# A change to a kernel

A Trainium2 kernel in Tile. Each change is traced through the code before it is run; then its result is given, and at the end why.

## The inputs

From the reference program:

~~~python
D_MODEL = 1024
BATCH = 1
SEQ = 1024
DEPTH = 1
MEM_LEN = 256
HEAD_DIM = 64
Q_BLOCK = 128
EPS = 1e-6
SB_HEADS = 8
SB_WIDTH = SB_HEADS * HEAD_DIM
DIL_CONFIG = ((128, 1), (512, 4), (2048, 16))
N_DIL_GROUPS = 3
DIL_HEADS_PER_GROUP = 4
DIL_HEADS = N_DIL_GROUPS * DIL_HEADS_PER_GROUP
DIL_WIDTH = DIL_HEADS * HEAD_DIM
DIL_OUT_WIDTH = DIL_HEADS_PER_GROUP * HEAD_DIM
DIL_STREAM_KEYS = 128
ALIBI_MAX_BIAS = 8.0
MEM_HEADS = 4
MEM_HEAD_DIM = 128
MEM_WIDTH = MEM_HEADS * MEM_HEAD_DIM
N_BRANCHES = 3
IN_WIDTH = 3 * SB_WIDTH + 3 * DIL_WIDTH + MEM_WIDTH
IN_SPLITS = (SB_WIDTH, 2 * SB_WIDTH, 3 * SB_WIDTH,
             3 * SB_WIDTH + DIL_WIDTH, 3 * SB_WIDTH + 2 * DIL_WIDTH, 3 * SB_WIDTH + 3 * DIL_WIDTH)
PEER_HEADS = 8
PEER_KEYS = 128
PEER_EXPERTS = PEER_KEYS * PEER_KEYS
PEER_TOPK = 16
PEER_QDIM = 256
PEER_HALF = PEER_QDIM // 2
PEER_CHUNK = 128
kernel_name = 'hybrid_sb_dilated_mem_peer_block'
_drawn_inputs = setup_inputs
def setup_inputs(seed: int = 0) -> dict:
    key = jax.random.key(seed)
    ks = jax.random.split(key, 24)
    D = D_MODEL
    def nrm(k, shape, scale):
        return jax.random.normal(k, shape, jnp.float32) * scale
    def gain(k, n):
        return 1.0 + 0.02 * jax.random.normal(k, (DEPTH, n), jnp.float32)
    return {
        'x': nrm(ks[0], (BATCH, SEQ, D), 1.0),
        'mem': nrm(ks[1], (BATCH, MEM_LEN, D), 1.0),
        'g_mix': gain(ks[2], D),
        'g_mem': gain(ks[3], D),
        'w_in': nrm(ks[4], (DEPTH, D, IN_WIDTH), D ** -0.5),
        'w_mem_kv': nrm(ks[5], (DEPTH, D, 2 * MEM_WIDTH), D ** -0.5),
        'g_q_dil': gain(ks[6], HEAD_DIM),
        'g_k_dil': gain(ks[7], HEAD_DIM),
        'g_q_mem': gain(ks[8], MEM_HEAD_DIM),
        'g_k_mem': gain(ks[9], MEM_HEAD_DIM),
        'w_o_sb': nrm(ks[10], (DEPTH, SB_WIDTH, D), SB_WIDTH ** -0.5),
        'w_o_dil': nrm(ks[11], (DEPTH, DIL_OUT_WIDTH, D), DIL_OUT_WIDTH ** -0.5),
        'w_o_mem': nrm(ks[12], (DEPTH, MEM_WIDTH, D), MEM_WIDTH ** -0.5),
        'w_gate': nrm(ks[13], (DEPTH, D, N_BRANCHES * D), D ** -0.5),
        'b_gate': nrm(ks[14], (DEPTH, N_BRANCHES * D), 0.02),
        'w_out': nrm(ks[15], (DEPTH, D, D), D ** -0.5),
        'g_ffn': gain(ks[16], D),
        'w_peer_q': nrm(ks[17], (DEPTH, D, PEER_HEADS * PEER_QDIM), D ** -0.5),
        'peer_subkeys': nrm(ks[18], (DEPTH, PEER_HEADS, 2, PEER_KEYS, PEER_HALF), PEER_HALF ** -0.5),
        'peer_u': nrm(ks[19], (DEPTH, PEER_EXPERTS, D), D ** -0.5),
        'peer_v': nrm(ks[20], (DEPTH, PEER_EXPERTS, D), (PEER_HEADS * PEER_TOPK) ** -0.5),
    }
def setup_inputs(seed=0):
    import zlib
    import numpy as np
    out = dict(_drawn_inputs(seed))
    spreads = {}
    factors = {'g_mix': 5.316,
     'g_mem': 8.0,
     'g_q_dil': 8.0,
     'g_k_dil': 8.0,
     'g_q_mem': 8.0,
     'g_k_mem': 8.0,
     'b_gate': 8.0,
     'g_ffn': 42.388}
    for name, (base, spread) in spreads.items():
        noise = np.random.default_rng([zlib.crc32(name.encode()), seed]).standard_normal(out[name].shape)
        drawn = base * np.exp(spread * noise) if base else spread * noise
        out[name] = __import__('jax').numpy.asarray(drawn.astype(out[name].dtype))
    for name, factor in factors.items():
        out[name] = (out[name] * factor).astype(out[name].dtype)
    return out
~~~

## The kernel

This version passes the check below. Parts that the changes do not touch are left out, as marked.

~~~python
from contextlib import ExitStack
import concourse.bass as bass
import concourse.tile as tile
from concourse import mybir
from concourse._compat import with_exitstack
F32 = mybir.dt.float32
BF = mybir.dt.bfloat16
I32 = mybir.dt.int32
U32 = mybir.dt.uint32
AF = mybir.ActivationFunctionType
OP = mybir.AluOpType
AX = mybir.AxisListType.X
PSUM = bass.MemoryType.PSUM
DRAM = bass.MemoryType.DRAM
D = 1024
T = 1024
NT = T // 128
KD = D // 128
MEM = 256
EPS = 1e-6
HUGE = 1e30
SLOPES = [2.0 ** (-8.0 * (i + 1) / 12.0) for i in range(12)]
DIL = ((1, 1), (4, 4), (16, 7))
NB_SB = 12
F32R = mybir.dt.float32r
MANUAL = dict(engines={mybir.EngineType.Activation, mybir.EngineType.Pool})
GROUPS = (2, 3, 3)
DENSE = (4, 6)
ND = len(DENSE)
PAUSE = 4
LAG = 1
RUN = 22
BW = 320.0, 430.0
SLOW = 1.38, 1.1
SUM_NS, ROW_BYTES = 520.0, 128 * 4096 + 12 * 1024.0
LEAST = 1500.0
SPLIT = (0,)
AHEAD = 2
UP, VP = 5, 8
SUMS = 4
LISTS = 1.0, 0.5, 0.65
FIRST = 31
VLAG, SLAG = 34, 37
GMAX = max(GROUPS)
NMAX = GMAX * 128
SUB = 2
NS = SUB * 128
QB = 8
SETS = {AF.Exp: "natural_log_exp_and_others", AF.Ln: "natural_log_exp_and_others",
        AF.Gelu: "gelu_and_others", AF.Tanh: "gelu_and_others"}
class Pipe:
    def __init__(self):
        self.items = []
    def tick(self):
        for it in list(self.items):
            f = it.pop(0)
            if f is not None:
                f()
            if not it:
                self.items.remove(it)
    def push(self, *parts):
        self.items.append(list(parts))
    def flush(self):
        while self.items:
            self.tick()
@with_exitstack
def block_kernel(ctx: ExitStack, tc: tile.TileContext, io):
    nc = tc.nc
    pool = lambda name, bufs, **kw: ctx.enter_context(tc.tile_pool(name=name, bufs=bufs, **kw))
# ... lines 70 to 79 left out
    iota = keep.tile([128, 128], F32, bufs=1)
    spread = keep.tile([128, QB, 32], BF, bufs=1)
    front = ctx.enter_context(ExitStack())
    pool = lambda name, bufs: front.enter_context(tc.tile_pool(name=name, bufs=bufs))
    const = pool("const", 1)
    wp = pool("wp", 4)
# ... lines 86 to 88 left out
    kvp = pool("kvp", 1)
    tmp = pool("tmp", 2)
    small = pool("small", 2)
    TD = ND * 128
# ... lines 93 to 95 left out
    def bank():
        return ps.tile([128, 512], F32, name="bank")
    def mm(out, lhsT, rhs, **kw):
        n = 1
        for d in rhs.shape[1:]:
            n *= d
        cost[0] += 4 * (n / 2.4 + 2.5) * out.shape[0] / 128
        nc.tensor.matmul(out, lhsT, rhs, **kw)
    def flip(out, in_):
        cost[0] += 120
        nc.tensor.transpose(out, in_, ident)
    def actf(out, in_, f, **kw):
        s = SETS.get(f)
        if s and table[0] != s:
            nc.scalar.preload_act_table_set(s)
            table[0] = s
        nc.scalar.activation(out, in_, f, **kw)
    nc.gpsimd.iota(iota, pattern=[[1, 128]], base=0, channel_multiplier=0,
                   allow_small_or_imprecise_dtypes=True)
    dmat = tmp.tile([128, 2, NS], F32, name="S", bufs=1)[:, 0, :128]
    nc.gpsimd.iota(dmat, pattern=[[1, 4], [4, 32]], base=0, channel_multiplier=0,
                   allow_small_or_imprecise_dtypes=True)
    rows = keep.tile([128, 4], F32, bufs=1)
    rint = keep.tile([128, 2], I32, bufs=1)
    nc.gpsimd.iota(rint[:, 0:1], pattern=[[0, 1]], base=0, channel_multiplier=1)
    nc.vector.tensor_scalar(rint[:, 1:2], rint[:, 0:1], 31, None, op0=OP.bitwise_and)
    nc.vector.tensor_scalar(rint[:, 0:1], rint[:, 0:1], 5, None, op0=OP.logical_shift_right)
    nc.vector.tensor_copy(rows[:, 0:2], rint)
    nc.vector.tensor_scalar(rows[:, 1:2], rows[:, 1:2], 4.0, None, op0=OP.mult)
    nc.vector.tensor_add(rows[:, 2:3], rows[:, 0:1], rows[:, 1:2])
    nc.vector.tensor_scalar(dmat, dmat, rows[:, 2:3], None, op0=OP.subtract)
    ident = keep.tile([128, 128], F32, bufs=1)
    nc.vector.tensor_scalar(ident, dmat, 0.0, None, op0=OP.is_equal)
    diagneg = const.tile([128, 128], F32)
    nc.vector.tensor_scalar(diagneg, dmat, 0.0, -HUGE, op0=OP.is_le, op1=OP.mult)
    ntri = const.tile([128, 128], F32)
    nc.vector.tensor_scalar(ntri, dmat, 0.0, -1.0, op0=OP.is_le, op1=OP.mult)
    eps = const.tile([128, 1], F32)
    nc.vector.memset(eps, EPS)
    none = const.tile([128, 1], F32)
    nc.vector.memset(none, -1.0)
    nones = none.to_broadcast([128, 128])
    ones = const.tile([128, 128], F32)
    nc.vector.memset(ones, 1.0)
    ones64 = const.tile([128, 128], F32)
    nc.vector.memset(ones64, 0.0)
    nc.vector.memset(ones64[0:64, 0:64], 1.0)
    nc.vector.memset(ones64[64:128, 64:128], 1.0)
    nc.vector.tensor_scalar(rows[:, 3:4], rows[:, 0:1], 8.0, None, op0=OP.mult)
    for j in range(QB):
        nc.vector.tensor_scalar(spread[:, j, :], iota[:, :32], rows[:, 3:4], float(j), op0=OP.subtract,
                                op1=OP.is_equal)
    gofs, gwid, gnum, o = [], [], [], 0
# ... lines 149 to 153 left out
    EW = max(o, 2 * NS, 2 * MEM)
    gaps = const.tile([128, o], F32)
    def gap_tables():
        d32 = tmp.tile([128, 32], F32, name="on")
        nc.vector.tensor_scalar(d32, iota[:, :32], 4.0, rows[:, 1:2], op0=OP.mult, op1=OP.subtract)
        for (dil, nb), o, w, num in zip(DIL, gofs, gwid, gnum):
            diff = dmat if dil == 1 else d32
            for bd in range(num):
                c = o + (num - 1 - bd) * w
                t = gaps[:, c:c + w]
                bad = tmp.tile([128, 128], F32, name="on")[:, :w]
                b2 = tmp.tile([128, 128], F32, name="onm")[:, :w]
# ... lines 166 to 169 left out
                if dil > 4:
                    gi = small.tile([128, 32], I32, name="gi")
# ... lines 172 to 176 left out
    vecs = const.tile([128, io["vecs"].shape[1]], F32)
    nc.scalar.dma_start(vecs, io["vecs"])
    g_mix, g_mem = vecs[:, 0:8], vecs[:, 8:16]
    b_gate = vecs[:, 16:40]
    gq_dil, gk_dil = vecs[:, 40:41], vecs[:, 41:42]
    gq_mem, gk_mem = vecs[:, 42:43], vecs[:, 43:44]
    g_ffn = vecs[:, 44:52]
    hb = const.tile([128, 24], F32)
    nc.vector.tensor_scalar(hb, b_gate, 0.5, None, op0=OP.mult)
    gs = const.tile([128, 2], F32)
    nc.vector.tensor_scalar(gs[:, 0:1], gq_dil, 0.125, None, op0=OP.mult)
    nc.vector.tensor_scalar(gs[:, 1:2], gq_mem, 128.0 ** -0.5, None, op0=OP.mult)
    qpad = const.tile([128, 6, NMAX], F32)
# ... lines 190 to 192 left out
    c_sbk = dram.tile([4, 128, T], F32, name="c_sbk")
    c_sbv = dram.tile([4, 128, NT, 128], F32, name="c_sbv")
    c_dk = dram.tile([6, 128, T], F32, name="c_dk")
    c_dv = dram.tile([2, 128, NT, 128], F32, name="c_dv")
    c_dvc = dram.tile([4, T // 4, 4, 128], F32, name="c_dvc")
    c_mem = dram.tile([128, 2048], F32, name="c_mem")
    xres = dram.tile([NT, 128, D], F32, name="xres")
    h2s = dram.tile([NT, 128, D], F32, name="h2s")
    h2d = dram.tile([ND, 128, KD, 128], F32, name="h2d")
    gd = dram.tile([TD // 32, 128, 128, 32], F32, name="gd")
    def count(ap):
        n = 4.0
        for d in ap.shape:
            n *= d
        moved[0] += n
    def load(out, src):
        count(out)
        nc.sync.dma_start(out, src)
    BR = ((0, 4), (4, 2), (6, 4))
# ... lines 212 to 238 left out
    def halves(hi, lo, src):
        actf(hi, src, AF.Copy)
        nc.vector.tensor_sub(lo, src, hi)
        return hi, lo
    def row_buffer(kind):
        return gat.tile([128, D], F32, name=kind, bufs=UP if kind == "u" else VP)
    def spare():
        return row_buffer("u").bitcast(F32R), row_buffer("v").bitcast(F32R)
    class Weights:
        def __init__(self, gidx):
            self.order = weight_order(gidx)
            self.ready = []
            self.ahead = 1 if gidx == 0 else 2
        def prepare(self):
            e = next(self.order, None)
            if e is None:
                return
            key, i, ks, split = e
            w = wp.tile([128, 8, 128], F32, name="w")
            w = w[:, :ks.stop - ks.start]
            load(w, io[key][i][:, ks])
            if split:
                w = halves(*(x.rearrange("p (k c) -> p k c", k=8) for x in spare()), w)
            self.ready.append((key, i, w))
        def __call__(self, key, i):
            while len(self.ready) <= self.ahead:
                n = len(self.ready)
                self.prepare()
                if len(self.ready) == n:
                    break
            k, j, w = self.ready.pop(0)
            assert (k, j) == (key, i), (k, j, key, i)
            return w
    def rstd_rows(ssq, n, dim):
        y = tmp.tile([128, NMAX], F32, name="rs")
        a = tmp.tile([128, NMAX], F32, name="sq")
        nc.vector.tensor_scalar(ssq, ssq, 1.0 / dim, EPS, op0=OP.mult, op1=OP.add)
        actf(y[:, :n], ssq, AF.Ln)
        actf(y[:, :n], y[:, :n], AF.Exp, scale=-0.5)
        actf(a[:, :n], y[:, :n], AF.Square)
        nc.vector.scalar_tensor_tensor(a[:, :n], a[:, :n], -0.5, ssq, op0=OP.mult, op1=OP.mult)
        nc.vector.scalar_tensor_tensor(y[:, :n], a[:, :n], 1.5, y[:, :n], op0=OP.add, op1=OP.mult)
        return y
    def norm_T(xT, n, gain, out, every=KD):
        p = bank()
        for k in range(KD):
            sq = tmp.tile([128, NMAX], F32, name="sq")
            actf(sq[:, :n], xT[:, k, :n], AF.Square)
            mm(p[:, :n], ones, sq[:, :n], start=k == 0, stop=k == KD - 1)
            if k % every == every - 1:
                yield
        if gain is None:
            nc.vector.tensor_copy(out[:, 0, :], rstd_rows(p[:, :n], n, D)[:, :n])
            nc.vector.tensor_mul(out[:, 1, :], out[:, 0, :], out[:, 0, :])
            yield
            return
        y = rstd_rows(p[:, :n], n, D)
        for k in range(KD):
            nc.vector.scalar_tensor_tensor(out[:, k, :n], xT[:, k, :n], gain[:, k:k + 1], y[:, :n],
                                           op0=OP.mult, op1=OP.mult)
        yield
    def proj_T(w, h, n):
        p = bank()
        if type(w) is tuple:
            wh, wl = w
            for k in range(KD):
                hh, hl = (x[:, k % 4, :n] for x in h[1][k // 4])
                mmr(p[:, :n], wh[:, k, :], hh, start=k == 0, stop=False)
                mmr(p[:, :n], wl[:, k, :], hh, start=False, stop=False)
                mmr(p[:, :n], wh[:, k, :], hl, start=False, stop=k == KD - 1)
            return p
        for piece, o, m in pieces(h[0], n):
            for k in range(KD):
                mm(p[:, o:o + m], w[:, k, :], piece[:, k], start=k == 0, stop=k == KD - 1)
        return p
    def pieces(h, n):
        if type(h) is not list:
            return [(h[:, :, :n], 0, n)]
        return [(t[:, :, :min(NS, n - x * NS)], x * NS, min(NS, n - x * NS)) for x, t in enumerate(h)]
    def both(gidx, h, n):
        if gidx not in SPLIT:
            return h, None
        parts = []
        for k in range(0, KD, 4):
            parts.append(tuple(x.rearrange("p (k n) -> p k n", k=4) for x in spare()))
            halves(*(x[:, :, :n] for x in parts[-1]), (h[0] if type(h) is list else h)[:, k:k + 4, :n])
        return h, parts
    def head_norm(p, n, dim, lhs, done, rows=None):
        sq = tmp.tile([128, NMAX], F32, name="sq")
        actf(sq[:, :n], p[:, :n], AF.Square)
        def part():
            q = bank()
            mm(q[:, :n], lhs, sq[:, :n], start=True, stop=True)
            if rows is not None:
                nc.vector.tensor_mul(q[:, :n], q[:, :n], rows[:, 1, :])
            y = rstd_rows(q[:, :n], n, dim)
            if rows is not None:
                nc.vector.tensor_mul(y[:, :n], y[:, :n], rows[:, 0, :])
            done(y)
        return part
    def proj_wide(weights, key, first, h, G):
        ps_ = [bank() for _ in range(G)]
        for kp in range(4):
            w = weights(key, first + kp)
            ws = [x.rearrange("p a b -> p (a b)").rearrange("p (k c) -> p k c", k=2)
                  for x in (w if type(w) is tuple else (w,))]
            for i in range(G):
                c = slice(i * 128, (i + 1) * 128)
                for x in range(2):
                    k = 2 * kp + x
                    if len(ws) == 2:
                        hh, hl = (y[:, k % 4, c] for y in h[1][k // 4])
                        mmr(ps_[i], hh, ws[0][:, x], start=k == 0, stop=False)
                        mmr(ps_[i], hh, ws[1][:, x], start=False, stop=False)
                        mmr(ps_[i], hl, ws[0][:, x], start=False, stop=k == KD - 1)
                    else:
                        mm(ps_[i], h[0][:, k, c], ws[0][:, x], start=k == 0, stop=k == KD - 1)
            yield ps_
    def proj_v(w, hT, G, v, j0):
        p = bank()
        for i in range(G):
            for k in range(KD):
                mm(p[:, i * 128:(i + 1) * 128], hT[0][:, k, i * 128:(i + 1) * 128], w[:, k, :],
                   start=k == 0, stop=k == KD - 1)
        actf(v[:, j0:j0 + G, :], p[:, :G * 128].rearrange("p (g c) -> p g c", g=G), AF.Copy)
    def memory_kv(pipe, weights, mh, rows, cols):
        kv = big.tile([128, 2048], F32, name="big")
        kTm = kv[:, :1024].rearrange("p (h m) -> p h m", h=4)
        vm = kv[:, 1024:].rearrange("p (m c) -> p m c", m=2)
        for h in range(4):
            p = proj_T(weights("w_kv", h), mh, MEM)
            def done(y, p=p, h=h):
                nc.vector.scalar_tensor_tensor(kTm[:, h, :], p[:, :MEM], gk_mem, y[:, :MEM],
                                               op0=OP.mult, op1=OP.mult)
            part = head_norm(p, MEM, 128, ones, done, rows)
            pipe.tick()
            pipe.push(part)
            yield
        for ps_ in proj_wide(weights, "w_mv", 0, mh, 2):
            pipe.tick()
            yield
        for m, p in enumerate(ps_):
            nc.vector.tensor_scalar(vm[:, m], p, cols[:, m:m + 1], None, op0=OP.mult)
        nc.scalar.dma_start(c_mem, kv)
    def subs(G):
        return [(i, min(SUB, G - i)) for i in range(0, G, SUB)]
    def stick_breaking(pipe, weights, hT, n0, G, oT):
        N = G * 128
        t0 = n0 * 128
        vnew = oT[:, 6:10, :].rearrange("p a n -> p (a n)")[:, :G * 512].rearrange("p (g c) -> p g c", g=G)
        for ps_ in proj_wide(weights, "w_sv", 0, hT, G):
            pipe.tick()
            yield
        for x, y in enumerate(ps_):
            actf(vnew[:, x], y, AF.Copy)
        for p in range(4):
            kv = big.tile([128, 2048], F32, name="big")
            kT = kv[:, :1024]
            v = kv[:, 1024:].rearrange("p (t c) -> p t c", t=NT)
            if n0:
                load(kT[:, :t0], c_sbk[p, :, :t0])
                load(v[:, :n0], c_sbv[p, :, :n0])
            q = qpad[:, 2 * (p % 3):2 * (p % 3) + 2]
            pq = proj_T(weights("w_in", p), hT, N)
            for s in range(2):
                r = slice(64 * s, 64 * s + 64)
                nc.vector.tensor_scalar(q[r, s, :N], pq[r, :N], 0.125, None, op0=OP.mult)
            pipe.tick()
            yield
            pk = proj_T(weights("w_in", 4 + p), hT, N)
            actf(kT[:, t0:t0 + N], pk[:, :N], AF.Copy)
            pipe.tick()
            yield
            if n0 + G < NT:
                nc.scalar.dma_start(c_sbk[p, :, t0:t0 + N], kT[:, t0:t0 + N])
                nc.scalar.dma_start(c_sbv[p, :, n0:n0 + G], vnew[:, :, p * 128:(p + 1) * 128])
            def vs(y, x, p=p, v=v):
                if y < n0:
                    return v[:, y, 64 * x:64 * x + 64]
                return vnew[:, y - n0, p * 128 + 64 * x:p * 128 + 64 * x + 64]
# ... lines 419 to 421 left out
    def stick_single(pipe, kT, v, q, n, out):
        S = tmp.tile([128, 2, NS], F32, name="S", bufs=1)[:, :, :128]
        box = {}
        for b in range(n, -1, -2):
# ... lines 426 to 434 left out
            e = tmp.tile([128, EW], F32, name="e")[:, :512].rearrange("p (x s n) -> p x s n", x=2, s=2)
# ... lines 436 to 438 left out
            sp = tmp.tile([128, 2, NS], F32, name="sp").rearrange("p x (s n) -> p x s n", s=2)
# ... lines 440 to 454 left out
            def part2(b=b, bs=bs, e=e):
                if b == n:
                    box["o"] = bank()
                for x, y in enumerate(bs):
                    for s in range(2):
                        mm(box["o"][64 * s:64 * s + 64, :128], v(y, s), e[:, x, s],
                           start=y == n, stop=y == 0, skip_group_check=True)
                if bs[-1] == 0:
                    nc.vector.tensor_copy(out, box["o"][:, :128])
            pipe.tick()
            pipe.push(part1, part2)
            yield
    def stick_part(pipe, kT, v, q, n0, G, out):
        N = G * 128
        nl = n0 + G - 1
        S = tmp.tile([128, 2, NS], F32, name="S", bufs=1)
        box = {}
        for b in range(nl, -1, -1):
# ... lines 473 to 482 left out
            e = tmp.tile([128, EW], F32, name="e")[:, :2 * NS].rearrange("p (s n) -> p s n", s=2)
# ... lines 484 to 486 left out
            sp = tmp.tile([128, 2, NS], F32, name="sp")
# ... lines 488 to 502 left out
            def part2(b=b, c0=c0, e=e):
                if b == nl:
                    box["o"] = bank()
                for s in range(2):
                    mm(box["o"][64 * s:64 * s + 64, c0:N], v(b, s),
                       e[:, s, c0:N], start=b == nl, stop=b == 0, skip_group_check=True)
                if b == 0:
                    nc.vector.tensor_copy(out, box["o"][:, :N])
            pipe.tick()
            pipe.push(part1, part2)
            yield
    def dilated(pipe, weights, hT, n0, G, oT, between):
        N = G * 128
        t0 = n0 * 128
        for pp in range(2):
            ks, vs, b0s = [], [], []
            for g, (dil, nb) in enumerate(DIL):
# ... lines 520 to 523 left out
                kv = pool_.tile([128, cap * 128 if g == 0 else 2048], F32, name=name)
                k = kv[:, :cap * 128]
                w0 = (n0 - b0) * 128
                if n0:
                    load(k[:, :w0], c_dk[pr, :, b0 * 128:t0])
                if g == 0:
                    v = kvp.tile([128, cap, 128], F32, name="v")
# ... lines 531 to 533 left out
                else:
                    v = kv[:, 1024:].rearrange("p (h c d) -> p h c d", h=2, c=4)
                    vn = tmp.tile([128, 2, NS], F32, name="sp").rearrange("p s n -> p (s n)")
                    vn = vn[:, :N].rearrange("p (g c) -> p g c", c=128)
                pq = proj_T(weights("w_in", NB_SB + pr), hT, N)
                def done_q(y, pq=pq, g=g):
                    for s in range(2):
                        r = slice(64 * s, 64 * s + 64)
                        nc.vector.scalar_tensor_tensor(qpad[r, 2 * g + s, :N], pq[r, :N], gs[r, 0:1],
                                                       y[r, :N], op0=OP.mult, op1=OP.mult)
                part = head_norm(pq, N, 64, ones64, done_q)
                pipe.tick()
                pipe.push(part)
                yield
                pk = proj_T(weights("w_in", NB_SB + 6 + pr), hT, N)
                def done_k(y, pk=pk, k=k, w0=w0, pr=pr):
                    nc.vector.scalar_tensor_tensor(k[:, w0:w0 + N], pk[:, :N], gk_dil, y[:, :N],
                                                   op0=OP.mult, op1=OP.mult)
                    if n0 + G < NT:
                        nc.scalar.dma_start(c_dk[pr, :, t0:t0 + N], k[:, w0:w0 + N])
                part = head_norm(pk, N, 64, ones64, done_k)
                pipe.tick()
                pipe.push(part)
                yield
                proj_v(weights("w_in", NB_SB + 12 + pr), hT, G, vn, 0)
                if g == 0:
                    if n0 + G < NT:
                        nc.scalar.dma_start(c_dv[pp, :, n0:n0 + G], vn)
                else:
                    dst = c_dvc[pr - 2, n0 * 32:(n0 + G) * 32].rearrange("(t a) c d -> c a t d", a=32)
                    for c in range(4):
                        nc.scalar.dma_start(dst[c], vn[32 * c:32 * c + 32])
                pipe.tick()
                yield
                ks.append(k)
# ... lines 569 to 576 left out
            for _ in range(2):
                next(between)
                yield
            for i in range(G):
                n = n0 + i
                on = tmp.tile([128, 128], F32, name="on")
                for s in range(2):
                    j = 2 * pp + s
                    P = tmp.tile([128, EW], F32, name="e")
# ... lines 586 to 614 left out
                    mx = small.tile([128, 4], F32, name="mx", bufs=3)
# ... lines 616 to 621 left out
                    def part0(P=P, chunks=chunks, full=full, sts=[]):
                        sts.clear()
                        for c in range(0, len(chunks), 4):
                            pt = bank()
                            part = chunks[c:c + 4]
                            for x, (_, _, m, pc) in enumerate(part):
                                flip(pt[:m, x * 128:(x + 1) * 128], P[:, pc:pc + m])
                            st = tmp.tile([128, 512], F32, name="pT")
                            f = max(0, min(4, full - c))
                            if f:
                                actf(st[:, :f * 128], pt[:, :f * 128], AF.Copy)
                            for x in range(f, len(part)):
                                m = part[x][2]
                                actf(st[:m, x * 128:(x + 1) * 128], pt[:m, x * 128:(x + 1) * 128], AF.Copy)
                            sts.append(st)
# ... lines 637 to 652 left out
                    def part2(on=on, i=i, pp=pp):
                        pt = bank()
                        flip(pt[:, :128], on)
                        actf(oT[:, 4 + pp, i * 128:(i + 1) * 128], pt[:, :128], AF.Copy)
                    pipe.tick()
                    pipe.push(part0, part1, *([part2] if s else []))
                    yield
    def memory_attn(pipe, weights, hT, n0, G, oT):
        N = G * 128
        kv = wide.tile([128, 8 * NMAX], F32, name="wide")[:, :2048]
        load(kv, c_mem)
        kTm = kv[:, :1024].rearrange("p (h m) -> p h m", h=4)
        vm = kv[:, 1024:].rearrange("p (m c) -> p m c", m=2)
        for h in range(4):
            pq = proj_T(weights("w_in", NB_SB + 18 + h), hT, N)
            parts = [memory_part(hT, i, g, oT, h, kTm, vm) for i, g in subs(G)]
            def done(y, pq=pq, parts=parts):
                for (box, *_), (i, g) in zip(parts, subs(G)):
                    c = slice(i * 128, (i + g) * 128)
                    q = box["q"] = tmp.tile([128, NS], F32, name="q")
                    nc.vector.scalar_tensor_tensor(q[:, :g * 128], pq[:, c], gs[:, 1:2], y[:, c],
                                                   op0=OP.mult, op1=OP.mult)
            part = head_norm(pq, N, 128, ones, done)
            pipe.tick()
            steps = [lambda fs=fs: [f() for f in fs] for fs in zip(*(p[1:] for p in parts))]
            pipe.push(part, *steps)
            yield
    def memory_part(hT, i0, G, oT, h, kTm, vm):
        N = G * 128
        box = {}
        def scores():
# ... lines 684 to 686 left out
            mx = box["mx"] = small.tile([128, 8], F32, name="mxm", bufs=4)
            nc.vector.tensor_reduce(mx[:, 0:G], z[:, :G, :], AX, OP.max)
            nc.vector.tensor_scalar(mx[:, 2:2 + G], mx[:, 0:G], -1.0, None, op0=OP.mult)
            if i0:
                P = tmp.tile([128, NMAX], F32, name="rs")[:, None, :MEM]
            else:
                P = tmp.tile([128, 2, MEM], F32, name="S", bufs=1)
# ... lines 694 to 698 left out
        def mix():
            pt = bank()
            for i in range(G):
                for m in range(2):
                    flip(pt[:, (2 * i + m) * 128:(2 * i + m + 1) * 128],
                         box["P"][:, i, m * 128:(m + 1) * 128])
            st = tmp.tile([128, 2, NS], F32, name="sp").rearrange("p s n -> p (s n)")
            actf(st[:, :G * 256], pt[:, :G * 256], AF.Copy)
            box["st"] = st
        def mix2():
            st = box["st"]
            o = bank()
            for i in range(G):
                for m in range(2):
                    mm(o[:, i * 128:(i + 1) * 128], st[:, (2 * i + m) * 128:(2 * i + m + 1) * 128],
                       vm[:, m, h * 128:(h + 1) * 128], start=m == 0, stop=m == 1)
            box["on"] = on = tmp.tile([128, 2, 128], F32, name="onm")
            for i in range(G):
                nc.vector.tensor_scalar(on[:, i, :], o[:, i * 128:(i + 1) * 128],
                                        box["mx"][:, 6 + i:7 + i], None, op0=OP.mult)
        def back():
            pt = bank()
            for i in range(G):
                flip(pt[:, i * 128:(i + 1) * 128], box["on"][:, i, :])
            actf(oT[:, 6 + h, i0 * 128:i0 * 128 + N], pt[:, :N], AF.Copy)
        return box, scores, mix, mix2, back
    def gating(pipe, weights, hT, N, oT, mT):
        for n in range(8):
            for br, (k0, nk) in enumerate(BR):
                p = proj_T(weights("w_gate", br * 8 + n), hT, N)
                t = tmp.tile([128, EW], F32, name="e")
                actf(t[:, :N], p[:, :N], AF.Tanh, bias=hb[:, br * 8 + n:br * 8 + n + 1], scale=0.5)
                pipe.tick()
                yield 1
                wo = weights("w_o", n)
# ... lines 734 to 744 left out
    def out_proj(weights, mT, n0, G, x2, xT):
        for i in range(G):
            load(x2[:, i, :], io["x"][n0 + i])
        for half in range(2):
            for ps_ in proj_wide(weights, "w_out", 4 * half, mT, G):
                yield 1
            for i, p in enumerate(ps_):
                xs = x2[:, i, half * 512:half * 512 + 512]
                nc.vector.scalar_tensor_tensor(xs, p, 0.5, xs, op0=OP.mult, op1=OP.add)
            for k in range(4 * half, 4 * half + 4, 2) if xT is not None else ():
                pt = bank()
                for j in range(2):
# ... lines 757 to 763 left out
    def ffn_norm(x2, n0, G, h2T, plain):
        gffn = wp.tile([128, 8, 128], F32, name="w").rearrange("p a b -> p (a b)")
        load(gffn, bass.AP(tensor=io["g_ffn"].tensor, offset=io["g_ffn"].offset,
                                        ap=[[0, 128], [1, D]]))
        h2 = wide.tile([128, GMAX, D], F32, name="wide")
        scale = []
        for i in range(G):
            st = small.tile([128, 4], F32, name="st")
# ... lines 772 to 794 left out
    def ffn_store(h2, n0, G, h2T):
        for i in range(G):
            n = n0 + i
            if n in DENSE:
                nc.scalar.dma_start(h2d[DENSE.index(n)],
                                    h2T[i // SUB][:, :, i % SUB * 128:i % SUB * 128 + 128])
            else:
                nc.scalar.dma_start(h2s[n], h2[:, i])
            yield
    def top16(vals, idx, data, tied=False):
        first = nc.vector.max(vals[:, 0:8], data)
        if tied:
            tc.keep_in_program_order(first)
        nc.vector.max_index(idx[:, 0:8], vals[:, 0:8], data)
        nc.vector.match_replace(data, vals[:, 0:8], data, -3e38)
        nc.vector.max(vals[:, 8:16], data)
        nc.vector.max_index(idx[:, 8:16], vals[:, 8:16], data)
    def select(pipe, weights, h2T, n0, G, out, scale):
        N = G * 128
        sides(9999)
        subk = big.tile([128, 16, 128], F32, name="big")
        load(subk, io["subk"])
        scs = [wide.tile([128, 8 * NMAX], F32, name="wide")[:, :2048].rearrange("p (a b) -> p a b", a=16)
               if G > SUB and i == 1 else sc.tile([128, 16, 128], F32, name="sc") for i in range(G)]
        lists = [new_lists()]
        last = n0 + G == NT
        if last or n0 == 0:
            early[:] = [tk.tile([128, 8, 2, 16], F32, name="f16")]
        if last:
            a, b = (gm.tile([128, 2, 2, 128], F32, name="ab") for _ in range(2))
# ... lines 825 to 831 left out
        def begin(room, sel, m):
            idx = room[:, 896:896 + m]
            nc.vector.scalar_tensor_tensor(idx, sel[:, 0, :m], 128.0, sel[:, 1, :m], op0=OP.mult, op1=OP.add)
            iI = keep.tile([128, 128], I32, name="iI", bufs=3)
            nc.vector.tensor_copy(iI[:, :m], idx)
            entry.update(n=n0, iI=iI, have=m, limit=FIRST)
            out.append(entry)
        for hp in range(16):
            p = proj_T(weights("w_pq", hp), h2T, N)
            q = tmp.tile([128, EW], F32, name="e")
            actf(q[:, :N], p[:, :N], AF.Copy)
            def part(hp=hp, q=q):
                z = bank()
                for i in range(G):
                    mm(z[:, i * 128:(i + 1) * 128], q[:, i * 128:(i + 1) * 128], subk[:, hp, :],
                       start=True, stop=True)
                for i in range(G):
                    if scale:
                        actf(scs[i][:, hp, :], z[:, i * 128:(i + 1) * 128], AF.Copy, scale=scale[i])
                    else:
                        actf(scs[i][:, hp, :], z[:, i * 128:(i + 1) * 128], AF.Copy)
            def first(hp=hp):
                for l, x in zip(lists, scs):
                    half_list(hp, x, *l)
                for f, l, x in zip(early, lists, scs):
                    for h0, h1, at in STAGES[:-1]:
                        if (last or n0 == 0) and hp == 2 * h1 - 1:
                            room = x.rearrange("p a b -> p (a b)")
                            sel = None
                            for sel in pick(room, l, f, h0, h1, at):
                                pass
                            if h0 == 0 and l is lists[0]:
                                begin(room, sel, 16 * h1)
            pipe.tick()
            pipe.push(part, first)
            next(stores[n0], None)
            yield
        pipe.flush()
        side.append(topk(n0, G, scs, out, lists, entry))
    def new_lists():
        return (tk.tile([128, 8, 2, 16], F32, name="s16", bufs=2), tk.tile([128, 8, 2, 16], U32, name="i16"),
                tk.tile([128, 8, 16], F32, name="ts"), tk.tile([128, 8, 16], U32, name="pos"))
    def half_list(hp, scores, s16, i16, ts, pos, tied=False):
        h = hp // 2
        top16(s16[:, h, hp % 2, :], i16[:, h, hp % 2, :], scores[:, hp, :], tied)
        if hp % 2:
            cand = candidates(scores)
            pairs(cand, s16, h)
            top16(ts[:, h, :], pos[:, h, :], cand[:, h, :])
    def candidates(sc):
        return sc.rearrange("p a b -> p (a b)")[:, 0:896].rearrange("p (h c) -> p h c", h=8)
    def pairs(cand, s16, h):
        for a0, na, nb, o in ((0, 4, 16, 0), (4, 12, 4, 64)):
            shape = [128, na, nb]
            nc.vector.tensor_add(cand[:, h, o:o + na * nb].rearrange("p (a b) -> p a b", a=na),
                                 s16[:, h, 0, a0:a0 + na, None].to_broadcast(shape),
                                 s16[:, h, 1, None, :nb].to_broadcast(shape))
    early = []
    STAGES = [(0, 4, (256, 384, 448, 512, 512, 0)), (4, 6, (256, 320, 352, 512, 512, 0)),
              (6, 8, (256, 320, 352, 512, 512, 0))]
    def pick(room, l, f16, h0, h1, at):
        _, i16, _, pos = l
# ... lines 894 to 923 left out
    def topk(n0, G, scs, out, lists, entry):
        for i in range(G):
# ... lines 926 to 937 left out
            if i >= len(lists) or 0 < n0 < NT - G:
                f16 = tk.tile([128, 8, 2, 16], F32, name="f16")
# ... lines 940 to 953 left out
            else:
                begun = i == 0 and bool(entry)
                t = entry if begun else dict(n=n0 + i, iI=keep.tile([128, 128], I32, name="iI", bufs=3), have=0)
                nc.vector.tensor_copy(t["iI"][:, t["have"]:], idx[:, t["have"]:])
                gk = keep.tile([128, 128], F32, name="gk", bufs=3)
# ... lines 959 to 961 left out
            pt = pg.tile([128, 512], F32, name="pt") if behind[0] else bank()
            if n0 + i in DENSE:
# ... lines 964 to 966 left out
                sl = gm.tile([128, 3, 128], F32, name="sl", bufs=1)
# ... lines 968 to 974 left out
            iT = keep.tile([128, 4, QB, 4], I32, name="iT", bufs=3)
# ... lines 976 to 981 left out
    def turn(out, src):
        tok = ident.rearrange("p (c q j) -> p c q j", c=4, q=4)
        for q in range(4):
            mm(out[32 * q:32 * q + 32].rearrange("p (c j) -> p c j", c=4), src, tok[:, :, q, :],
               start=True, stop=True, skip_group_check=True)
    def phase1(gidx, n0, G, out):
        N = G * 128
        pipe = Pipe()
        weights = Weights(gidx)
        if gidx == 0:
            nc.scalar.preload_act_table_set(SETS[AF.Ln])
            table[0] = SETS[AF.Ln]
            memT = big.tile([128, 8, MEM], F32, name="big")
# ... lines 995 to 1002 left out
                                                   op0=OP.mult, op1=OP.subtract)
                weights.prepare()
            side_ = big.tile([128, 8, MEM], F32, name="big")
            mrows, mcols = side_[:, 0:2], side_[:, 2]
        hT = wide.tile([128, 8, NMAX], F32, name="wide")
        load(hT[:, :, :N], io["xT"][:, :, n0 * 128:n0 * 128 + N])
        norm = norm_T(hT, N, g_mix, hT, 2)
        if gidx == 0:
            kv = memory_kv(pipe, weights, (None, mem), mrows, mcols)
            yield next(kv)
            for _ in norm_T(memT, MEM, None, mrows):
                pass
            for m in range(2):
                nc.vector.scalar_tensor_tensor(side_[:, 3, :128], mrows[:, 0, m * 128:(m + 1) * 128], 1.0, ident,
                                               op0=OP.mult, op1=OP.mult, accum_out=mcols[:, m:m + 1])
            for _ in range(4):
                next(norm)
                yield next(kv)
            next(norm)
            yield next(kv)
            hT = both(gidx, hT, N)
            yield from kv
            weights.ahead = AHEAD
            gap_tables()
        else:
            yield from norm
            hT = both(gidx, hT, N)
        oT = act.tile([128, 10, NMAX], F32, name="oT")
        yield from stick_breaking(pipe, weights, hT, n0, G, oT)
        mem = memory_attn(pipe, weights, hT, n0, G, oT)
        yield from dilated(pipe, weights, hT, n0, G, oT, mem)
        yield from mem
        mT = wide.tile([128, 8, NMAX], F32, name="wide")
        pipe.flush()
        yield from gating(pipe, weights, hT, N, oT, mT)
        x2 = wide.tile([128, GMAX, D], F32, name="wide")
        plain = gidx == 0
        h2T = [big.tile([128, 8, NS], F32, name="big")] if plain else []
        yield from out_proj(weights, both(gidx, mT, N), n0, G, x2, h2T[0] if plain else None)
        h2T = h2T or [big.tile([128, 8, NS], F32, name="big") for _ in subs(G)]
        scale = yield from ffn_norm(x2, n0, G, h2T, plain)
        yield from select(pipe, weights, (h2T, None), n0, G, out, scale if plain else None)
    def quarters(dram_tile, c):
        return [dram_tile[32 * c:32 * c + 32, 256 * k:256 * k + 256] for k in range(4)]
    class Experts:
        def __init__(self):
            self.tile = None
            self.us, self.vs, self.todo, self.behind = [], [], [], []
            self.done = self.rows = self.sums = 0
        def fetch(self, kind, ap):
            t = row_buffer(kind)
            nc.gpsimd.indirect_dma_start(out=t, out_offset=None, in_=io[kind],
                                         in_offset=bass.IndirectOffsetOnAxis(ap=ap, axis=0))
            (self.us if kind == "u" else self.vs).append(t)
            self.rows += 1
        def supply(self):
            while len(self.us) < UP:
                if self.tile is None:
# ... lines 1061 to 1064 left out
                    h = gw.tile([128, D], F32, name="h", bufs=1)
                    nc.sync.dma_start(h, h2s[n])
                    t.update(h=h, parts=gw.tile([128, 128], F32, name="parts"))
# ... lines 1068 to 1076 left out
        def starved(self):
            return self.at == self.tile["limit"] if self.tile else not ready
        def more(self):
            self.supply()
            held = self.tile and self.starved() and not self.todo
            return bool(self.todo or self.behind) and not held
        def run_behind(self):
            for it in list(self.behind):
                f = it.pop(0)
                if f:
                    f()
                if not it:
                    self.behind.remove(it)
# ... lines 1090 to 1103 left out
        def gelu(self, t, b):
            t["ge"] = gw.tile([128, 32], F32, name="gel")
            actf(t["ge"], t["parts"][:, 32 * b:32 * b + 32], AF.Gelu)
        def scale(self, t, b):
            nc.vector.tensor_mul(t["ge"], t["ge"], t["gk"][:, 32 * b:32 * b + 32])
        def turn(self, t):
            pt = pg.tile([128, 512], F32, name="pt")
            turn(pt[:, :32], t["ge"])
            t["w"] = gw.tile([128, 4, QB], F32, name="wT")
            nc.vector.tensor_copy(t["w"], pt[:, :32].rearrange("p (c j) -> p c j", c=4))
        def weights(self, t, c):
            t["wz", c] = gw.tile([128, QB, 32], F32, name="wz")
            nc.vector.tensor_mul(t["wz", c], t["w"][:, c, :, None].to_broadcast([128, QB, 32]), spread)
        def sum(self, t, b, c, j):
            if b == c == 0 and j == SUMS - 1:
                t["po"] = [pg.tile([128, 512], F32, name="po" + x) for x in "ab"]
# ... lines 1120 to 1132 left out
            if j == 3:
                t["row"] = gw.tile([128, 256], F32, name="row", bufs=1)
                for k, src in enumerate(quarters(xres[t["n"]], c)):
                    nc.sync.dma_start(t["row"][32 * k:32 * k + 32], src)
            if j == QB - 1:
                nc.vector.tensor_add(t["row"], t["row"], o)
                for k, dst in enumerate(quarters(io["out"][t["n"]], c)):
                    nc.scalar.dma_start(dst, t["row"][32 * k:32 * k + 32])
                self.done += c == 3
    def mmr(out, lhsT, rhs, **kw):
        cost[0] += rhs.shape[-1] / 2.4 + 3
        nc.tensor.matmul(out, lhsT, rhs, **kw)
    at = [-1]
    def room():
        if late_pool:
            at[0] += 1
            name = ("g", "g", "pu", "pv")[at[0] % 4]
            if name == "g":
                return late_pool[0].tile([128, TD // 32, 8, 32], F32, name="g").rearrange("p b i t -> p (b i) t")
            return late_pool[0].tile([128, 64, 32], F32, name=name, bufs=1)
        return big.tile([128, 64, 32], F32, name="big")
    def gate_matrix():
        late = None
        for i in range(ND):
            yield i
            sl = chosen.pop(0)
            for tb in range(4):
                sg = [room() for _ in range(2)]
                for t4 in range(0, 32, 2):
                    t = tb * 32 + t4
                    ab = gm.tile([128, 2, 2, 128], F32, name="ab")
# ... lines 1164 to 1171 left out
                    def late(ab=ab, sg=sg, t4=t4, i=i, tb=tb):
                        p = bank()[:, :256]
                        for x in range(2):
                            mm(p[:, x * 128:(x + 1) * 128], ab[:, 1, x], ab[:, 0, x], start=True, stop=True)
                        pv = p.rearrange("p (t i) -> p t i", t=2)
                        for h in range(2):
                            actf(sg[h][:, :, t4:t4 + 2].rearrange("p i t -> p t i"),
                                 pv[:, :, h * 64:(h + 1) * 64], AF.Copy)
                        if t4 == 30:
                            for h in range(2):
                                nc.scalar.dma_start(gd[i * 4 + tb, :, h * 64:(h + 1) * 64, :], sg[h])
                                count(sg[h])
# ... lines 1184 to 1189 left out
    C = 2
    def dense():
        st = ctx.enter_context(ExitStack())
        da, db, dp = (st.enter_context(tc.tile_pool(name="d" + x, bufs=2)) for x in "abc")
        late_pool.append(dp)
        first = da.tile([128, C, D], F32, name="ur")
        da.tile([128, 72], F32, name="pad", bufs=1)
        whole = dp.tile([128, C, D], F32, name="vr")
# ... lines 1198 to 1200 left out
        def split_tokens():
            hh = db.tile([128, KD, TD], F32R, name="hh", bufs=1)
            hl = db.tile([128, KD, TD], F32R, name="hl", bufs=1)
            for i in range(ND):
                r = whole[:, i].rearrange("p (k t) -> p k t", k=KD)
                c = slice(i * 128, (i + 1) * 128)
                actf(hh[:, :, c], r, AF.Copy)
                nc.vector.tensor_sub(hl[:, :, c], r, hh[:, :, c])
            return hh, hl
        def raw(src, name):
            r = (da if name == "ur" else dp).tile([128, C, D], F32, name=name)
            load(r, src)
            return r
        count_of = {"u": 0, "v": 0}
        def split(r, x, name):
            count_of[name] += 1
            n = count_of[name] % (2 if side else 3)
            if n == 2:
                both = sc.tile([128, 16, 128], F32, name="sc")
            else:
                home = dp if n else da if name == "v" else db
                both = home.tile([128, 16, 128], F32, name="p" + name, bufs=1)
# ... lines 1223 to 1228 left out
        def near(e):
            if e % C == 0:
                ur[e // C + 1] = raw(io["uT"][e // C + 1], "ur") if e + C < 128 else None
            return ur[e // C]
        def take(e):
            us[e] = split(near(e), e % C, "u")
        def early(e):
            a = bank()[:, :TD].rearrange("p (i t) -> p i t", i=ND)
            u = near(e)
            for k in range(KD):
                mm(a, u[:, e % C, k * 128:(k + 1) * 128], whole[:, :, k * 128:(k + 1) * 128], start=k == 0,
                   stop=k == KD - 1)
            w = ws[e] = dp.tile([128, TD], F32, name="w", bufs=RUN + 2)
            actf(w.rearrange("p (i t) -> p i t", i=ND), a, AF.Gelu)
        def product(e, a):
            if e + 2 < 128:
                take(e + 2)
            uh, ul = us.pop(e)
            for k in range(KD):
                kc = slice(k * 128, (k + 1) * 128)
                mmr(a, uh[:, kc], hh[:, k, :], start=k == 0, stop=False, skip_group_check=True)
                mmr(a, ul[:, kc], hh[:, k, :], start=False, stop=False, skip_group_check=True)
                mmr(a, uh[:, kc], hl[:, k, :], start=False, stop=k == KD - 1, skip_group_check=True)
            w = ws[e] = dp.tile([128, TD], F32, name="w", bufs=RUN + 2)
            actf(w, a, AF.Gelu)
        def gate_load(b):
            if b < 16:
                gts[b] = dp.tile([128, TD // 32, 8, 32], F32, name="g")
                load(gts[b], gd[:, :, 8 * b:8 * b + 8, :].rearrange("b p i t -> p b i t"))
# ... lines 1258 to 1266 left out
        wait[0] = True
        while next(gates) < ND:
            steps += 1
            cost[0] += 800
# ... lines 1271 to 1287 left out
        def take_v(e):
            if e % C == 0:
                vr[e // C + 1] = raw(io["vd"][e // C + 1], "vr") if e + C < 128 else None
            vs[e] = split(vr[e // C], e % C, "v")
        def weigh(e):
            if e % 8 == 0:
                gate_load(e // 8 + 1)
            w = ws.pop(e)
            nc.vector.tensor_mul(w.rearrange("p (b t) -> p b t", t=32), w.rearrange("p (b t) -> p b t", t=32),
                                 gts[e // 8][:, :, e % 8, :])
            wh = da.tile([128, TD], F32R, name="wh", bufs=3)
            wl = da.tile([128, TD], F32R, name="wl", bufs=3)
            actf(wh, w, AF.Copy)
            nc.vector.tensor_sub(wl, w, wh)
            return wh, wl
# ... lines 1303 to 1322 left out
        for i in range(ND):
            r = da.tile([128, C, D], F32, name="ur")[:, 0]
# ... lines 1325 to 1331 left out
    def sides(n):
        while n and side and not wait[0]:
            if next(side[0], 0) == 0:
                side.pop(0)
            n -= 1
# ... lines 1337 to 1361 left out
    def fill(nside):
        c, m = cost[0], moved[0]
        if next(filler[0], 0) == 0:
            filler[0] = None
        spent = (cost[0] - c + 50) * slow[0], (moved[0] - m) / bw[0]
        c, m = cost[0], moved[0]
        credit[0] += nside * share[0]
        sides(int(credit[0]))
        credit[0] %= 1.0
        cost[0], moved[0] = c, m
        return spent
# ... lines 1373 to 1395 left out
def kernel(**inputs):
# ... lines 1397 to 1401 left out
    def blocks(w):
        k, n = w.shape
        return w.reshape(k // 128, 128, n // 128, 128).transpose(2, 1, 0, 3)
    def rows(w):
        return w.reshape(4, 2, 128, 512).transpose(0, 2, 1, 3).reshape(4, 128, 8, 128)
    col = lambda v: v.reshape(-1, 128).T
# ... lines 1408 to 1436 left out
    io = {k: nc.dram_tensor("in_" + k, v.shape, F32, kind="ExternalInput").ap() for k, v in arrays.items()}
    io["out"] = nc.dram_tensor("out", (NT, 128, D), F32, kind="ExternalOutput").ap()
# ... lines 1439 to 1444 left out
~~~

## The check

Each version is built for the chip and then run in the instruction-level simulator with its race detector on. The run must end, and the outputs must be finite and agree with the reference within bounds. A version can fail by a data race, a semaphore race, a deadlock, NaN or inf, wrong values, a read of memory that it has not written, or a refusal by the build. The simulator fills memory that was never written with NaN and refuses most reads of bytes that still belong to an earlier tile. Tile gives a tile its slot at its first write; tiles of one tag take their slots in the order in which the code first writes them, while other ready work may be reordered; a deadlock over slots is found when the kernel is built.

## Change 1, to the kernel above

~~~diff
--- before.py
+++ after.py
@@ -366,13 +366,12 @@
         kTm = kv[:, :1024].rearrange("p (h m) -> p h m", h=4)
         vm = kv[:, 1024:].rearrange("p (m c) -> p m c", m=2)
         for h in range(4):
+            pipe.tick()
             p = proj_T(weights("w_kv", h), mh, MEM)
             def done(y, p=p, h=h):
                 nc.vector.scalar_tensor_tensor(kTm[:, h, :], p[:, :MEM], gk_mem, y[:, :MEM],
                                                op0=OP.mult, op1=OP.mult)
-            part = head_norm(p, MEM, 128, ones, done, rows)
-            pipe.tick()
-            pipe.push(part)
+            pipe.push(*[None] * (h == 0), head_norm(p, MEM, 128, ones, done, rows))
             yield
         for ps_ in proj_wide(weights, "w_mv", 0, mh, 2):
             pipe.tick()
@@ -1006,20 +1005,19 @@
             mrows, mcols = side_[:, 0:2], side_[:, 2]
         hT = wide.tile([128, 8, NMAX], F32, name="wide")
         load(hT[:, :, :N], io["xT"][:, :, n0 * 128:n0 * 128 + N])
-        norm = norm_T(hT, N, g_mix, hT, 2)
+        norm = norm_T(hT, N, g_mix, hT, 4)
         if gidx == 0:
             kv = memory_kv(pipe, weights, (None, mem), mrows, mcols)
+            yield next(kv)
             yield next(kv)
             for _ in norm_T(memT, MEM, None, mrows):
                 pass
             for m in range(2):
                 nc.vector.scalar_tensor_tensor(side_[:, 3, :128], mrows[:, 0, m * 128:(m + 1) * 128], 1.0, ident,
                                                op0=OP.mult, op1=OP.mult, accum_out=mcols[:, m:m + 1])
-            for _ in range(4):
+            for _ in range(3):
                 next(norm)
                 yield next(kv)
-            next(norm)
-            yield next(kv)
             hT = both(gidx, hT, N)
             yield from kv
             weights.ahead = AHEAD
~~~

### Trace

1. The hunks, in diff order.
   - `memory_kv`: `pipe.tick()` moves ahead of `proj_T`. The push becomes `pipe.push(*[None] * (h == 0), head_norm(...))`, so h=0 has an empty stage first. This touches tag `sq` of `tmp`, the `bank` tag, `kTm` and `rows`.
   - `norm_T(hT, N, g_mix, hT, 4)`: `every` goes from 2 to 4, which changes only the yield points.
   - `phase1`: a second `yield next(kv)` stands before the `norm_T(memT, ...)` loop. The interleaving loop runs 3 times, and the last `next(norm)`/`next(kv)` pair goes away. This touches `mrows`, `mcols` and `hT`.

2. Does the push expression have the intended shape? `*[None] * (h == 0)` unpacks `[None] * True`, one None, for h=0, and nothing for h=1..3. `head_norm` is evaluated as an argument, so its Square is emitted at push time, after `proj_T`. `tick` pops one entry per item and skips None. The expression is well formed.

3. Is `norm` advanced far enough before `both(gidx, hT, N)`? With `every` 4, `norm_T` yields at k=3, at k=7 and once after the gain loop, so three times. Three `next(norm)` calls reach the last yield, after every `out[:, k, :n]` is written. With `every` 2 there were five yields and five calls. For other values of `gidx`, `yield from norm` exhausts it. The normalisation is complete in both cases.

4. Is `kv` driven to its end? It yields 4 times over h and 4 times in `proj_wide`, 8 in all. The new code takes 2 + 3 = 5, and `yield from kv` takes the other 3. `mcols` is read only after the last of them. No StopIteration arises.

5. Does a part read `mrows` before it is written? By trips:
   - h=0: tick on an empty pipe, then push [None, part0].
   - h=1: tick removes the None, then push [part1].
   - Then `norm_T(memT, MEM, None, mrows)` writes `out[:, 0, :]` and `out[:, 1, :]`.
   - h=2: tick runs part0 and part1, whose `tensor_mul(q, q, rows[:, 1, :])` follows those writes in program order.
   
   The delay serves exactly this purpose, and the values are right.

6. What does the delay hold meanwhile? `head_norm` has `sq = tmp.tile([128, NMAX], F32, name="sq")`, written by `actf(sq[:, :n], p[:, :n], AF.Square)`. The only reader is inside the part: `mm(q[:, :n], lhs, sq[:, :n], ...)`. `tmp = pool("tmp", 2)` and the tile call gives no `bufs`, so `sq` has two slots. After the two `next(kv)` calls, sq#0 (h=0) and sq#1 (h=1) are both written, and both readers sit in unexecuted closures. Both slots are occupied.

7. What asks for `sq` next? `norm_T(memT, ...)` at k=0 makes `sq = tmp.tile([128, NMAX], F32, name="sq")` and writes it with Square: this is sq#2. It needs the slot of sq#0 or sq#1, which is released only after part0's or part1's matmul. Those are emitted in h=2's tick, after all of `norm_T(memT)` and after the first `next(norm)`.

8. Could the scheduler lift part0's matmul forward? That matmul does not read `mrows`; it needs `ones`, sq#0 and its output `q = bank()`. Tag `bank` is first written in code order: the two `proj_T` banks, then `norm_T(memT)`'s `p`, then `norm(hT)`'s `p`, then part0's `q`. The first write of `norm_T(memT)`'s `p` is `mm(p[:, :n], ones, sq[:, :n], start=k == 0, ...)`, which reads sq#2. The cycle: sq#2 waits for sq#0 or sq#1 to be released; the release waits for a part's matmul; that matmul first-writes `q`, which comes after `norm_T`'s `p`; `p` waits for sq#2. More PSUM banks would not break it, because the order, not the count, closes the cycle.

9. Did the earlier order hold both slots too? There, only sq#0 was held during `norm_T(memT)` and the first two squares of `norm(hT)`, so the other slot rotated. h=1's Square then took that slot, and the immediate tick issued part0's matmul, which freed sq#0 before `rstd_rows` took its `a` from the same tag. At most two were ever needed at once. Now three are.

10. Do the left-out lines of `phase1` matter? The omitted span precedes `weights.prepare()` in the memory set-up. It cannot run closures of a `pipe` item pushed later, and the driver between yields has no access to that local `pipe`.

11. Weighing: values, yields and reads are sound. The cycle over the two `sq` slots and the `bank` order exists on every schedule and is met while building, before any simulated instruction. The forecast is a deadlock over slots.

Verdict before the run: it deadlocks (chance of passing: 4 in 100).

### Result

The version deadlocked.

~~~text
DeadlockException: Deadlock detected!
Tile sq_272 (needed by I-273, InstActivation from kernel.py::112) is waiting for a slot of tag 'sq' (without tag= or offset=, a tile's tag is its name) of pool 'tmp' (bufs=2); all of that tag's slots are held by sq_236, sq_269.
Tile w_513 (needed by I-514, InstDMACopy from kernel.py::210) is waiting for a slot of tag 'w' (without tag= or offset=, a tile's tag is its name) of pool 'wp' (bufs=4); all of that tag's slots are held by w_347, w_405, w_456, w_495.
If the tiles on a line above must be live at the same time, raise bufs= for their tag or give some of them another tag.
  line 1437, in kernel: with tile.TileContext(nc) as tc:
~~~

## Trying a fix

Steps 6 to 8 found this fault: sq_236 and sq_269 are the squares of h=0 and h=1, and sq_272 is the first square of norm_T(memT). The w_513 line is likely downstream. The cure moves h=0's square into unused side_[:, 4], keeping both deferrals.

~~~diff
--- before.py
+++ after.py
@@ -324,6 +324,7 @@
             halves(*(x[:, :, :n] for x in parts[-1]), (h[0] if type(h) is list else h)[:, k:k + 4, :n])
         return h, parts
-    def head_norm(p, n, dim, lhs, done, rows=None):
-        sq = tmp.tile([128, NMAX], F32, name="sq")
+    def head_norm(p, n, dim, lhs, done, rows=None, sq=None):
+        if sq is None:
+            sq = tmp.tile([128, NMAX], F32, name="sq")
         actf(sq[:, :n], p[:, :n], AF.Square)
         def part():
@@ -362,5 +363,5 @@
                    start=k == 0, stop=k == KD - 1)
         actf(v[:, j0:j0 + G, :], p[:, :G * 128].rearrange("p (g c) -> p g c", g=G), AF.Copy)
-    def memory_kv(pipe, weights, mh, rows, cols):
+    def memory_kv(pipe, weights, mh, rows, cols, held):
         kv = big.tile([128, 2048], F32, name="big")
         kTm = kv[:, :1024].rearrange("p (h m) -> p h m", h=4)
@@ -372,5 +373,5 @@
                 nc.vector.scalar_tensor_tensor(kTm[:, h, :], p[:, :MEM], gk_mem, y[:, :MEM],
                                                op0=OP.mult, op1=OP.mult)
-            pipe.push(*[None] * (h == 0), head_norm(p, MEM, 128, ones, done, rows))
+            pipe.push(*[None] * (h == 0), head_norm(p, MEM, 128, ones, done, rows, None if h else held))
             yield
         for ps_ in proj_wide(weights, "w_mv", 0, mh, 2):
@@ -1008,5 +1009,5 @@
         norm = norm_T(hT, N, g_mix, hT, 4)
         if gidx == 0:
-            kv = memory_kv(pipe, weights, (None, mem), mrows, mcols)
+            kv = memory_kv(pipe, weights, (None, mem), mrows, mcols, side_[:, 4])
             yield next(kv)
             yield next(kv)
~~~

Only h=1 now holds an sq slot across both norms, so the other slot can rotate. Row 4 of side_ is disjoint from mrows, mcols and the scratch row 3, and no space is added. At most four banks are live, as before the change. The earlier first write of side_ keeps the order memT, side_, kv. The remaining risk lies in unprinted pool sizes and the shifted use of the weight and spare buffers. Chance of passing: 85 in 100.

The patched version passed the check.

The patched version passed, which confirms that freeing one `sq` slot ends the cycle; it was not run on a chip. The patch cures the fault for the check and gives up no part of the change. "Only h=1 now holds an sq slot across both norms" is false: that slot is freed in h=2's tick, after the first `next(norm)`, and the squares of h=2 and h=3 are held across later parts of `norm`. "At most four banks are live, as before the change" is right for the patched version but wrong for the code before the change. There the first step of `proj_wide` wrote its two banks and `part` of h=3 then wrote its `q`, while the `p` of h=3 and the `p` of `norm`, whose fifth `next(norm)` was still to come, were live: five banks.

## Why change 1 failed

The rule that decides the case, first writes of one tag in code order, comes from the stated check; the holders come from the message. Before the change, no more than one pending closure held a square while `norm_T(memT, MEM, None, mrows)` or a part of `norm` ran, so the second of the two `sq` slots could rotate.

On a chip. The build stops while the instructions are being ordered, so no program exists and nothing reaches a chip.

The trace in hindsight. The forecast was right. Steps 6 to 8 decided it and hold. Recounted: `norm` yields at k=3, k=7 and after the gain loop, 3; `kv` yields 4 + 4 = 8, of which 2 + 3 are taken and 3 remain; the parts of h=0 and h=1 both run in the tick of h=2. Step 10 touched left-out lines of `phase1` but rested on `pipe` being local. The result settles that the two holders are tiles of tag `sq`; that the `mrows` order of step 5 gives right values is borne out by the patched version, which keeps that schedule and passes.

To carry over. When a change delays closures in a software pipeline, count the tiles each pending closure still holds against `bufs` of their tag, and check whether code that now runs before the closures asks for another tile of that tag.
